# A change to a kernel

A Trainium2 kernel in Tile. Each change is traced through the code before it is run; then its result is given, and at the end why.

## The inputs

From the reference program:

~~~python
D_MODEL = 1024
BATCH = 1
SEQ = 512
DEPTH = 2
HEAD_DIM = 64
ROPE_DIMS = HEAD_DIM // 4
ROPE_THETA = 500000.0
Q_BLOCK = 128
CONV_W = 3
CONV_WIDTH = 512
DIFF_HEADS = 4
DIFF_V_DIM = 2 * HEAD_DIM
NSA_HEADS = 8
NSA_GROUPS = 2
NSA_HPG = NSA_HEADS // NSA_GROUPS
CMP_BLOCK = 32
CMP_STRIDE = 16
SEL_BLOCK = 64
SEL_TOPK = 16
N_LOCAL_SEL = 2
WINDOW = 512
PHI_HIDDEN = 128
BRANCH_WIDTH = 512
N_BRANCHES = 3
D_FF = 2816
ALPHA = (2 * DEPTH) ** 0.25
BETA = (8 * DEPTH) ** -0.25
LN_EPS = 1e-5
NEG = -1e30
BIG = 1e30
COL_SIZES = (CONV_WIDTH, CONV_WIDTH, CONV_WIDTH,
             DIFF_HEADS * 2 * HEAD_DIM, DIFF_HEADS * 2 * HEAD_DIM, DIFF_HEADS * DIFF_V_DIM,
             NSA_HEADS * HEAD_DIM, 6 * NSA_GROUPS * HEAD_DIM, N_BRANCHES * NSA_HEADS,
             N_BRANCHES * D_MODEL)
D_IN = sum(COL_SIZES)
SPLIT_POINTS = tuple(int(c) for c in np.cumsum(COL_SIZES)[:-1])
N_MIXERS = 2
N_A_LAYERS = (DEPTH + 1) // 2
N_B_LAYERS = DEPTH // 2
RMS_EPS = 1e-6
def setup_inputs(seed=0):
    out = dict(first_inputs(seed))
    for name, value in second_inputs(seed + 1).items():
        if name != "x":
            out[name + "_2"] = value
    return out
def setup_inputs(seed=0):
    import zlib
    import numpy as np
    out = dict(_drawn_inputs(seed))
    spreads = {}
    factors = {'diff_lambda': 2.957,
     'diff_subln': 6.569,
     'ffn_conv_b': 3.234,
     'a_gate_b_2': 8.0,
     'b_w1_2': 8.0,
     'b_w2_2': 8.0,
     'b_a0_2': 3.055,
     'b_a1_2': 3.023,
     'b_a2_2': 3.154,
     'b_gn_b_2': 8.0,
     'nsa_cmp_pos': 4.416,
     'a_conv_b_2': 3.256,
     'a_b_out_2': 3.48}
    for name, (base, spread) in spreads.items():
        noise = np.random.default_rng([zlib.crc32(name.encode()), seed]).standard_normal(out[name].shape)
        drawn = base * np.exp(spread * noise) if base else spread * noise
        out[name] = __import__('jax').numpy.asarray(drawn.astype(out[name].dtype))
    for name, factor in factors.items():
        out[name] = (out[name] * factor).astype(out[name].dtype)
    return out
~~~

## The kernel

This version passes the check below. Parts that the changes do not touch are left out, as marked.

~~~python
import math
from contextlib import ExitStack, contextmanager
import numpy as np
import concourse.bass as bass
import concourse.tile as tile
from concourse import mybir
F32 = mybir.dt.float32
F32R = mybir.dt.float32r
I32 = mybir.dt.int32
AF = mybir.ActivationFunctionType
OP = mybir.AluOpType
AX = mybir.AxisListType
S = 512
D = 1024
NT = 4
# ... lines 16 to 23 left out
        self.tiles, self.n = tiles, n
# ... lines 25 to 28 left out
LEADS = dict(ffn=(0, 22, 1), cross=(0, 1, 2), mlp=(0, 1, 2), lru=(8, 9))
# ... lines 30 to 57 left out
def const_cols():
# ... lines 59 to 73 left out
    for nm, a in (("cos", cs), ("sin", sn)):
        a = np.concatenate([a, a], 1).reshape(NT, 128, 16).transpose(1, 0, 2).reshape(128, 64)
        c.add(nm, a)
# ... lines 77 to 87 left out
def vec_cols(p):
# ... lines 89 to 99 left out
    for nm, src in (("lcb", "a_conv_b"), ("bin", "a_b_in"), ("gb", "a_gate_b"), ("lam", "a_lambda"), ("w0", "b_w0"),
                    ("a0", "b_a0"), ("kk", "b_k_k"), ("ka", "b_k_a"), ("rk", "b_r_k"), ("gng", "b_gn_g"), ("gnb", "b_gn_b")):
        c.add(nm, col(g(src).reshape(-1)))
# ... lines 103 to 105 left out
def layout(p):
    a = {"x": np.ascontiguousarray(p["x"][0])}
    cc, vc = const_cols(), vec_cols(p)
    a["cst"], a["vec"] = cc.array(), vc.array()
# ... lines 110 to 113 left out
        rows.append(np.concatenate([p["diff_lambda"][l].reshape(-1), np.tile(p["diff_subln"][l], 4),
                                    np.zeros(256, np.float32)]))
    for l in range(2):
        rows += [p["ln_gains_2"][l, j] for j in range(6)]
    rows += [p["a_b_out_2"][0], p["mem_norm_2"], p["b_gn_g_2"][0], p["b_gn_b_2"][0]]
    a["rows"] = np.ascontiguousarray(np.stack(rows))
    w2 = p["nsa_phi_w2"]
    a["phi2"] = np.ascontiguousarray(np.concatenate([w2, w2], 3))
    for l in range(2):
        w = p["w_in"][l]
        a[f"wq{l}"] = n_units(np.ascontiguousarray(w[:, 3072:3584][:, HP]))
        a[f"wkv{l}"] = n_units(w[:, 3584:4376], 396)
        a[f"wd{l}"] = n_units(w[:, 1536:3072])
        a[f"wa{l}"] = t_units(w[:, 0:1536])
        a[f"wg{l}"] = t_units(w[:, 4376:7448])
        a[f"wphi{l}"] = np.ascontiguousarray(
            p["nsa_phi_w1"][l].reshape(2, 2, 8, 128, 128).transpose(0, 1, 3, 2, 4)).reshape(4, 128, 1024)
        wb = p["w_branch"][l]
        wb = np.stack([wb[0], wb[1], wb[2][HP]])
        a[f"wb{l}"] = np.ascontiguousarray(
            wb.reshape(3, 4, 128, 4, 2, 128).transpose(0, 3, 2, 4, 1, 5)).reshape(12, 128, 1024)
        a[f"wo{l}"] = n_units(p["w_o"][l])
        a[f"wu{l}"] = t_units(p["ffn_w_up"][l])
        a[f"wn{l}"] = n_units(p["ffn_w_down"][l])
    g = lambda n: p[n + "_2"][0]
    a["mem"] = np.ascontiguousarray(p["mem_2"][0])
    a["cst2"] = rwkv_consts()
    a["wli"] = t_units(g("a_w_in"))
    a["wlg"] = np.ascontiguousarray(
        g("a_gate_w").reshape(8, 2, 128, 2, 128).transpose(0, 2, 3, 1, 4)).reshape(8, 128, 512)
    a["wlo"] = n_units(g("a_w_out"))
    wr = g("b_w_rkv")
    a["wrr"], a["wrk"], a["wrv"] = t_units(wr[0]), t_units(wr[1]), n_units(wr[2])
    cols = lambda w: w.reshape(8, 128, -1).transpose(1, 0, 2)
    a["wrwa"] = np.ascontiguousarray(np.concatenate([cols(g("b_w1")), cols(g("b_a1"))], 2)).reshape(1, 128, 1024)
    a["wrg1"] = np.ascontiguousarray(cols(g("b_g1"))).reshape(1, 128, 1024)
    tiles = lambda w: w.reshape(-1, 8, 128).transpose(1, 0, 2)
    a["wrl"] = np.ascontiguousarray(np.concatenate([tiles(g("b_w2")), tiles(g("b_a2"))], 1))
    a["wrg2"] = np.ascontiguousarray(tiles(g("b_g2")))
    a["wro"] = n_units(g("b_w_o"))
    for i in range(2):
        a[f"wcq{i}"] = t_units(p["c_w_q_2"][i])
        a[f"wck{i}"] = t_units(np.ascontiguousarray(p["c_w_kv_2"][i][:, :1024]))
        a[f"wcv{i}"] = n_units(np.ascontiguousarray(p["c_w_kv_2"][i][:, 1024:]))
        a[f"wco{i}"] = n_units(p["c_w_o_2"][i])
        a[f"wmu{i}"] = t_units(p["m_w_up_2"][i])
        a[f"wmd{i}"] = n_units(p["m_w_down_2"][i])
    return a, cc.off, vc.off
class Core:
    def __init__(self, ctx, tc, I, out, coff, voff):
        self.tc, self.nc, self.I, self.out = tc, tc.nc, I, out
        nc = tc.nc
        P = lambda n: ctx.enter_context(tc.tile_pool(name=n, bufs=1))
        self.gb = self.sb = P("gb")
        self.nb, self.rp, self.cfg, self.nph = None, None, {}, 0
        self.wp = P("wp")
        self.ps = ctx.enter_context(tc.tile_pool(name="ps", bufs=1, space=bass.MemoryType.PSUM))
        self.dr = ctx.enter_context(tc.tile_pool(name="dr", bufs=1, space=bass.MemoryType.DRAM))
        self.coff, self.voff, self.led, self.kvd = coff, voff, {}, {}
# ... lines 173 to 179 stand in the diff
        self.ident_r = self.sb.tile([128, 128], F32R, name="ident_r")
        self.mask_r = self.sb.tile([128, 128], F32R, name="mask_r")
        nc.scalar.activation(self.ident_r, self.ident, AF.Copy)
        nc.scalar.activation(self.mask_r, self.c("mask"), AF.Copy)
        self.hsel = self.c("hsel")
    def c(self, n):
        o, w = self.coff[n]
        return self.cst[:, o:o + w]
    def v(self, n, j=None):
        o, w = self.voff[n]
        return self.vec[:, o:o + w] if j is None else self.vec[:, o + j:o + j + 1]
    def t(self, shape, tag, bufs, dt=F32, name=None):
        return self.sb.tile(shape, dt, tag=tag, bufs=self.cfg.get(tag, bufs), name=name or tag)
    def g(self, shape, tag, bufs, dt=F32, name=None):
        return self.gb.tile(shape, dt, tag=tag, bufs=bufs, name=name or tag)
    @contextmanager
    def phase(self, which="sb", **cfg):
        old = getattr(self, which), self.cfg
        self.nph += 1
        with self.tc.tile_pool(name=f"{which}{self.nph}", bufs=1, reuse_waits="tile") as p:
            setattr(self, which, p)
            if which == "sb":
                self.cfg = cfg
            yield
            setattr(self, which, old[0])
            self.cfg = old[1]
    def late(self, ins):
        return self.tc.keep_in_program_order(ins)
    def in_turn(self, ins, prev):
        self.tc.add_manual_dep(ins.ins, prev.ins.name, NOSYNC, reason="order")
    def banks(self, n):
        return [self.bank("mm") for _ in range(min(n, 3))] + [self.bank("av") for _ in range(n - 3)]
    def bank(self, tag):
        return self.ps.tile([128, 512], F32, tag=tag, bufs={"mm": 3, "av": 1, "sc": 2, "tr": 2}[tag], name=tag)
    def row(self, i, w=1024, o=0, tag=None):
        if tag:
            t = self.t([128, w], tag, 1, name="row")
        elif self.nb is not None:
            t = self.nb.tile([128, w], F32, tag="row", bufs=3, name="row")
        else:
            t = self.t([128, w], "pp", 3, name="row")
        self.row_dma(t, i, w, o)
        return t
    def row_dma(self, t, i, w, o):
        src = self.I["rows"]
        self.late(self.nc.sync.dma_start(t, bass.AP(tensor=src.tensor, offset=src.offset + i * 1024 + o,
                                                    ap=[[0, 128], [1, w]])))
    def W(self, name, u):
        nc = self.nc
        w = self.I[name].shape[2]
        st = self.wp.tile([128, w], F32, tag="wst", bufs=2, name="wst")
        nc.sync.dma_start(st, self.I[name][u])
        hi = self.wp.tile([128, w], F32R, tag="whi", bufs=4, name="whi")
        lo = self.wp.tile([128, w], F32R, tag="wlo", bufs=3, name="wlo")
        nc.scalar.activation(hi, st, AF.Copy)
        nc.gpsimd.tensor_sub(lo, st, hi.bitcast(F32))
        return hi, lo
    def W_in(self, name, u, his, los):
        nc = self.nc
        st = self.wp.tile([128, 1024], F32, tag="wst", bufs=2, name="wst")
# ... lines 240 to 274 left out
    def lead(self, name, us, xT):
        w = [self.W(name, u) for u in us]
        pss = [self.bank("mm") for _ in us]
# ... lines 278 to 283 left out
        for u, ps in zip(us, pss):
# ... lines 285 to 289 left out
        ps = self.bank("mm")
# ... lines 291 to 295 left out
    def nmm(self, name, u0, xT, evac, cb=512, nk=8, tail=1, toks=NT, t0=0, tag="mm", side=()):
        pss = self.banks(toks) if tag == "mm" else [self.bank(tag) for _ in range(toks)]
# ... lines 298 to 323 left out
    def rsqrt(self, v, n, iters=3):
# ... lines 325 to 331 left out
        for _ in range(iters):
# ... lines 333 to 336 left out
    def rs1(self, v, n=1.0):
# ... lines 338 to 344 left out
        for _ in range(3):
# ... lines 346 to 360 left out
    def rows(self, name, n=1):
        return Rows([self.g([128, 1024], "x4", 4, name=name) for _ in range(4)], n)
    def newT(self):
        return self.big([128, KC, S], name="xTh"), self.big([128, KC, S], name="xTl")
    def pairs(self, T):
        return [(T[0][:, k, :], T[1][:, k, :]) for k in range(KC)]
    def pair(self, tag):
        return [self.t([128, S], tag, 8, F32R, n) for n in ("ph", "pl")]
    def ln_half(self, x, t, cb, st):
        if cb == 0:
            st[t] = self.g([128, 2, 6], "bst", 4)
        self.nc.vector.bn_stats(st[t][:, cb, :], x[:, t, cb * 512:cb * 512 + 512])
    def skew(self, gen=None):
        for _ in gen or ():
            pass
    def ln_fin(self, x, t, st, g, b, xT):
        nc = self.nc
        mv = self.g([128, 2], "bmv", 4)
        nc.vector.bn_aggr(mv, st[t])
        nm = self.g([128, 1], "rsq", 12)
        nc.vector.tensor_scalar(nm, mv[:, 0:1], -1.0, None, op0=OP.mult)
        ve = self.g([128, 1], "rsq", 12)
        nc.vector.tensor_scalar(ve, mv[:, 1:2], LN_EPS, None, op0=OP.add)
        hs = [x[:, t, i * 512:i * 512 + 512] for i in range(2)]
        for i in range(1 if t == NT - 1 else 2):
            nc.scalar.activation(hs[i], hs[i], AF.Identity, bias=nm)
            nc.gpsimd.tensor_mul(hs[i], hs[i], g[:, i * 512:i * 512 + 512])
        rs = self.rs1(ve)
        yield
        if t == NT - 1:
            nc.vector.scalar_tensor_tensor(hs[1], hs[1], nm, g[:, 512:1024], op0=OP.add, op1=OP.mult)
        for i in range(2):
            nc.vector.scalar_tensor_tensor(hs[i], hs[i], rs, b[:, i * 512:i * 512 + 512], op0=OP.mult, op1=OP.add)
        yield
        if xT is not None:
            self.to_T(x[:, t, :], xT, t)
    def rope(self, z, t, heads):
        nc = self.nc
        cs, sn = self.c("cos")[:, t * 16:t * 16 + 16], self.c("sin")[:, t * 16:t * 16 + 16]
        shp = list(heads.shape[:-1]) + [16]
        if len(shp) == 3:
            cb = cs.unsqueeze(1).to_broadcast(shp)
            sb = sn.unsqueeze(1).to_broadcast(shp)
        else:
            cb = cs.unsqueeze(1).unsqueeze(1).to_broadcast(shp)
            sb = sn.unsqueeze(1).unsqueeze(1).to_broadcast(shp)
        m1 = self.t(shp, "rope", 4)
        m2 = self.t(shp, "rope", 4)
        h = heads[..., 0:16]
        nc.vector.tensor_mul(m1, h, cb)
        nc.vector.tensor_mul(m2, h, sb)
        nc.vector.tensor_sub(heads[..., 0:8], m1[..., 0:8], m2[..., 8:16])
        nc.vector.tensor_add(heads[..., 8:16], m2[..., 0:8], m1[..., 8:16])
    def mixer(self, l, xT, x, xsrc):
        nc = self.nc
        merged = self.rows("merged", 2)
        zkv = self.big([128, NT, 792], F32, "zkv")
        zq = self.big([128, NT, 512], F32, "zq")
        for cb in range(2):
            def ev(t, ps, cb=cb):
                nc.scalar.activation(zkv[:, t, cb * 396:cb * 396 + 396], ps, AF.Copy)
            self.nmm(f"wkv{l}", cb * 4, xT, ev, cb=396)
        mT = self.mem_tiles(l)
# ... lines 424 to 437 stand in the diff
            o = (3 + 2 * kind) * 128
            nc.gpsimd.tensor_copy(V[kind], zkv[:, :, o:o + 128])
            ps = self.bank("tr")
            for t in range(NT):
                o = (2 + 2 * kind) * 128
                nc.tensor.transpose(ps[:, t * 128:t * 128 + 128], zkv[:, t, o:o + 128], self.ident)
            self.split(kTh[kind], kTl[kind], ps)
        kc_h = self.t([128, 2, 32], "kch", 1, F32R)
        kc_l = self.t([128, 2, 32], "kcl", 1, F32R)
        for g in range(2):
            r = slice((1 - g) * 64, (1 - g) * 64 + 64)
            for k_ in (kc_h, kc_l):
                nc.gpsimd.memset(k_[r, g, :].bitcast(F32), 0.0)
        vc = self.t([128, 128], "vc", 1)
        wphi = [[self.t([128, 512], "q", 8, name="wphi") for _ in range(4)] for _ in range(2)]
        for a in range(2):
            for c in range(4):
                self.late(nc.sync.dma_start(wphi[a][c], self.I[f"wphi{l}"][2 * a + c // 2][:, c % 2 * 512:c % 2 * 512 + 512]))
        for a in range(2):
            KK = self.t([128, 2, 528], "pp", 3, name="KK")
            nc.vector.memset(KK[:, :, 511:528], 0.0)
            ps = self.bank("tr")
            for t in range(NT):
                nc.tensor.transpose(ps[:, t * 128:t * 128 + 128], zkv[:, t, a * 128:a * 128 + 128], self.ident)
            for g in range(2):
                r = slice(64 * g, 64 * g + 64)
                nc.scalar.activation(KK[0:64, g, 0:512], ps[r], AF.Copy)
                nc.vector.tensor_copy(KK[64:128, g, 0:511], ps[r, 1:512])
            kp = self.t([128, 16, 2, 32], "pp", 3, name="kp")
            for g in range(2):
                nc.vector.tensor_tensor(
                    kp[:, :, g, :],
                    bass.AP(tensor=KK.tensor, offset=KK[:, g, :].offset,
                            ap=[KK.ap[0], [2, 16], [16, 32]]),
                    self.v(f"pos{l}{a}").unsqueeze(2).to_broadcast([128, 16, 32]), op=OP.add)
            hp = self.bank("av")
            for c in range(16):
                nc.tensor.matmul(hp[:, 0:64], wphi[a][c // 4][:, c % 4 * 128:c % 4 * 128 + 128],
                                 kp[:, c].rearrange("p g n -> p (g n)"), start=c == 0, stop=c == 15)
            w2 = self.t([128, 128], "phi2", 1)
            nc.gpsimd.dma_start(w2, self.I["phi2"][l, a])
            if a == 0:
                ht = self.t([128, 64], "ht", 1)
                nc.scalar.activation(ht, hp[:, 0:64], AF.Gelu)
                kps = self.bank("sc")
                nc.tensor.matmul(kps[:, 0:64], w2, ht, start=True, stop=True)
                for g in range(2):
                    r = slice(g * 64, g * 64 + 64)
                    self.split(kc_h[r, g], kc_l[r, g], kps[r, g * 32:g * 32 + 32])
            else:
                ht = self.t([128, 2, 4, 32], "pc", 1, name="ht2")
                for g in range(2):
                    nc.scalar.activation(
                        ht[:, g], hp[:, g * 32:g * 32 + 32].unsqueeze(1).to_broadcast([128, 4, 32]), AF.Gelu)
                vps = self.bank("sc")
                for g in range(2):
                    nc.tensor.matmul(vps[:, g * 64:g * 64 + 64], ht[:, g].rearrange("p a b -> p (a b)"),
                                     w2[:, 0:64], start=True, stop=True)
                nc.scalar.activation(vc, vps[:, 0:128], AF.Copy)
# ... lines 497 to 506 left out
        pct = [self.bank("tr") for _ in range(2)]
        for i in range(NT):
# ... lines 509 to 527 left out
            nc.vector.tensor_mul(ri, ri, gate[:, 0::3, i])
# ... lines 529 to 532 left out
        pcT = [self.t([128, S], "pt", 9, name="pcT") for _ in range(2)]
# ... lines 534 to 538 left out
        for j in range(4):
            av = self.bank("av")
            c32 = slice(j * 32, j * 32 + 32)
            for kind in range(2):
                PT = []
                for g in range(2):
# ... lines 545 to 549 left out
                    nc.vector.tensor_mul(rg, rg, gate[:, 3 * h + 1 + kind, :])
# ... lines 551 to 630 left out
        for h in range(4):
# ... lines 632 to 641 left out
            ss = self.g([128, NT], "sm4", 8)
            nc.scalar.activation(sq, av, AF.Square)
            nc.vector.tensor_reduce(ss, sq.rearrange("p (i d) -> p i d", i=4), axis=AX.X, op=OP.add)
            nc.vector.tensor_scalar(ss, ss, 1.0 / 128, LN_EPS, op0=OP.mult, op1=OP.add)
            rr = self.rsqrt(ss, NT)
# ... lines 647 to 742 left out
    def ffn(self, l, x, xT, pre=None):
# ... lines 744 to 746 left out
        def up(j):
# ... lines 748 to 759 left out
            nb = 9 if tag == "pt" else 8
            hh, hl = self.t([128, S], tag, nb, F32R, "hh"), self.t([128, S], tag, nb, F32R, "hl")
# ... lines 762 to 764 left out
        xT2 = self.newT()
        st = {}
        if pre is not None:
            work = self.workset()
        def down(gi):
            js = list(groups[gi])
            fin = gi == 2
            for cb in range(2):
                nu = len(js) // 2
                u0 = cb * 11 + js[0] // 2
                def evac(t, ps, cb=cb):
                    s = slice(cb * 512, cb * 512 + 512)
                    if gi == 0:
                        nc.vector.scalar_tensor_tensor(x[:, t, s], x[:, t, s], ALPHA, ps, op0=OP.mult, op1=OP.add)
                    else:
                        nc.vector.tensor_add(x[:, t, s], x[:, t, s], ps)
                    if fin:
                        self.ln_half(x, t, cb, st)
                        if cb == 1:
                            self.skew(fin_row(t))
                if fin and cb == 1:
                    self.tokens([hs[j] for j in js], kept, evac)
                    continue
                kept = []
                def keep(i):
                    kept.extend(self.W_in(f"wn{l}", 11 + js[0] // 2 + i, *self.halves(KEEP["ffn"][i])))
                self.nmm(f"wn{l}", u0, [hs[j] for j in js], evac, nk=len(js),
                         side=[lambda i=i: keep(i) for i in range(nu)] if fin else ())
            if fin:
                self.skew()
        def fin_row(t):
            yield from self.ln_fin(x, t, st, g, b, None if pre is not None else xT2)
            if pre is not None:
                yield from self.pre_norm(x, t, pre, work[t], xT2)
        self.lead(f"wu{l}", LEADS["ffn"], xT)
        for j in range(10):
            up(j)
        down(0)
        for j in range(10, 18):
            up(j)
        down(1)
        for j in range(18, 22):
            up(j)
        down(2)
        return x, self.pairs(xT2)
    def load_x(self):
        nc = self.nc
        x = self.rows("x")
        xT = self.newT()
        for t in range(NT):
            nc.sync.dma_start(x[:, t, :], self.I["x"][t * 128:t * 128 + 128, :])
            self.to_T(x[:, t, :], xT, t)
        return x, self.pairs(xT)
    def square(self, src, ss, i):
        j = self.nb.tile([128, 512], F32, tag="junk", bufs=1, name="junk")
        self.nc.scalar.activation(j[:, :src.shape[1]], src, AF.Square, accum_out=ss[:, i:i + 1])
    def rms(self, ss, n, eps):
        v = self.g([128, 1], "rsq", 12)
        self.nc.vector.tensor_scalar(v, ss[:, 0:1], ss[:, 1:2], n * eps, op0=OP.add, op1=OP.add)
# ... lines 824 to 830 stand in the diff
            e = nc.gpsimd if i == 0 else nc.vector
            e.tensor_mul(work[i], x[:, t, s], g[:, s])
        rs = self.rms(ss, D, RMS_EPS)
        yield
        dg = self.nb.tile([128, 128], F32, tag="dg", bufs=2, name="dg")
        nc.vector.tensor_scalar(dg, self.ident, rs, None, op0=OP.mult)
        ts = slice(t * 128, t * 128 + 128)
        for b in range(2):
            ps = self.bank("tr")
            for k in range(4):
                nc.tensor.matmul(ps[:, k * 128:k * 128 + 128], work[b][:, k * 128:k * 128 + 128], dg,
                                 start=True, stop=True)
            p3 = ps.rearrange("p (k t) -> p k t", k=4)
            if len(sink) == 2:
                self.split(sink[0][:, 4 * b:4 * b + 4, ts], sink[1][:, 4 * b:4 * b + 4, ts], p3)
            else:
                nc.scalar.activation(sink[0][:, 4 * b:4 * b + 4, ts], p3, AF.Copy)
    def post(self, x, t, work, ss):
        rs = self.rms(ss, D, RMS_EPS)
        yield
        for i in range(2):
            s = slice(i * 512, i * 512 + 512)
            self.nc.vector.scalar_tensor_tensor(x[:, t, s], work[i], rs, x[:, t, s], op0=OP.mult, op1=OP.add)
    def workset(self):
        return [[self.nb.tile([128, 512], F32, tag="work", bufs=8, name="work") for _ in range(2)] for _ in range(NT)]
    def out_proj(self, name, yT, x, post_g, pre_g, sink, bias=None, tiles=None):
        nc = self.nc
        work = self.workset()
# ... lines 859 to 865 stand in the diff
                self.square(ps, ss[t], cb)
                nc.vector.tensor_mul(work[t][cb], ps, gp[:, s])
            else:
                nc.vector.tensor_add(work[t][cb], ps, bo[:, s])
                self.square(work[t][cb], ss[t], cb)
                nc.gpsimd.tensor_mul(work[t][cb], work[t][cb], gp[:, s])
            if cb == 1:
                self.skew(fin_row(t))
        def fin_row(t):
            yield from self.post(x, t, work[t], ss[t])
            yield from self.pre_norm(x, t, gn, work[t], sink)
        if len(yT) == 2:
            for h in range(2):
                for cb in range(2):
                    self.nmm(name, 4 * cb, yT[h], lambda t, ps, cb=cb: ev(cb, t, ps), tail=1 if cb == 0 else 3,
                             toks=2, t0=2 * h)
                self.skew()
        else:
            self.two_pass(name, yT, ev, tiles)
        self.skew()
    def mem_tiles(self, i):
        nc = self.nc
        mT = [[self.t([128, 2, 256], "pt", 9, F32R, "memT") for _ in range(2)] for _ in range(4)]
        if i == 0:
            tmp = lambda n: self.t([128, 512], "tmp", 5, name=n)
            g = [tmp("row") for _ in range(2)]
            for b in range(2):
                self.row_dma(g[b], ROW_MEM, 512, b * 512)
            for t in range(2):
                ss = self.g([128, 2], "rsq", 12)
                w = []
                junk = self.t([128, 512], "pt", 9, name="junk")
                for b in range(2):
                    w.append(tmp("mem"))
                    nc.sync.dma_start(w[b], self.I["mem"][t * 128:t * 128 + 128, b * 512:b * 512 + 512])
                    nc.scalar.activation(junk, w[b], AF.Square, accum_out=ss[:, b:b + 1])
                rs = self.rms(ss, D, RMS_EPS)
                for b in range(2):
                    nc.vector.scalar_tensor_tensor(w[b], w[b], rs, g[b], op0=OP.mult, op1=OP.mult)
                    ps = self.bank("tr")
                    for k in range(4):
                        nc.tensor.transpose(ps[:, k * 128:k * 128 + 128], w[b][:, k * 128:k * 128 + 128], self.ident)
                    p3 = ps.rearrange("p (k t) -> p k t", k=4)
                    for k2 in range(2):
                        m = mT[2 * b + k2]
                        ts = slice(t * 128, t * 128 + 128)
                        self.split(m[0][:, :, ts], m[1][:, :, ts], p3[:, 2 * k2:2 * k2 + 2, :])
            self.memd = self.dr.tile([8, 128, 512], F32, name="memd")
        for a in range(8):
            v = mT[a // 2][a % 2].rearrange("p k t -> p (k t)").bitcast(F32)
            if i == 0:
                nc.sync.dma_start(self.memd[a], v)
            else:
                nc.sync.dma_start(v, self.memd[a])
        return [(mT[k // 2][0][:, k % 2], mT[k // 2][1][:, k % 2]) for k in range(8)]
    def mem_proj(self, i, mk):
        nc = self.nc
        tmp = lambda n: self.t([128, 512], "tmp", 5, name=n)
        kd = self.dr.tile([128, KC, 256], F32, name=f"kd{i}")
# ... lines 925 to 956 left out
        self.lead(f"wcq{i}", LEADS["cross"], xT)
        for m in range(8):
            ps = self.tmm(f"wcq{i}", m, xT)
            qs.append(self.pair("qqqqkkkk"[m]))
            self.split(qs[m][0], qs[m][1], ps, 1.0 / 16)
            if 2 <= m < 6:
                self.mem_split(kv, m - 2)
        o = []
        for h in range(4):
            P = self.t([128, NT, 256], "pp", 3, name="Pc")
            mx = self.g([128, NT], "sm4", 8)
            rs = self.g([128, NT], "sm4", 8)
            for t in range(NT):
                ts = slice(t * 128, t * 128 + 128)
                sc = self.bank("sc")
                for c in range(2):
                    m = 2 * h + c
                    self.mm3(sc[:, :256], qs[m][0][:, ts], qs[m][1][:, ts], kT[:, 0, m, :], kT[:, 1, m, :],
                             c == 0, c == 1)
                nc.vector.tensor_reduce(mx[:, t:t + 1], sc[:, :256], axis=AX.X, op=OP.max, negate=True)
                nc.scalar.activation(P[:, t, :], sc[:, :256], AF.Exp, bias=mx[:, t:t + 1], accum_out=rs[:, t:t + 1])
            ri = self.g([128, NT], "sm4", 8)
            nc.vector.reciprocal(ri, rs)
            for t in range(NT):
                nc.vector.tensor_scalar(P[:, t, :], P[:, t, :], ri[:, t:t + 1], None, op0=OP.mult)
            PT = []
            for kc in range(2):
                ps = self.bank("tr")
                for t in range(NT):
                    nc.tensor.transpose(ps[:, t * 128:t * 128 + 128], P[:, t, kc * 128:kc * 128 + 128], self.ident)
                PT.append(self.pair("pt"))
                self.split(PT[kc][0], PT[kc][1], ps)
            for c in range(2):
                m = 2 * h + c
                s = slice(m * 128, m * 128 + 128)
                ps = self.bank("mm")
                for kc in range(2):
                    self.mm3(ps, V[:, 0, kc, s], V[:, 1, kc, s], PT[kc][0], PT[kc][1], kc == 0, kc == 1)
                o.append(self.pair("qqqqkkkk"[m]))
                self.split(o[m][0], o[m][1], ps)
        T2 = self.newT()
        hold = []
        def tiles(i):
            if i % 2 == 0:
                hold.append(self.big([128, 2, 2, 1024], name="wres"))
            a = hold[-1][:, i % 2]
            return [a[:, 0]], [a[:, 1]]
        self.out_proj(f"wco{i}", o, x, post_g, pre_g, T2, tiles=[lambda i=i: tiles(i) for i in range(4)])
        return self.pairs(T2)
    def mlp(self, i, x, xT, post_g, pre_g, sink):
        nc = self.nc
        ends = [6, 12, 18, 22, 26, 32]
        groups = [range(a, b) for a, b in zip([0] + ends, ends)]
        hs = {}
        def up(j):
            ps = self.tmm(f"wmu{i}", j, xT)
            r = self.t([128, 512], "tmp", 5, name="relu")
            nc.scalar.activation(r, ps, AF.Relu)
            nc.vector.tensor_mul(r, r, ps)
# ... lines 1016 to 1022 stand in the diff
            sink.append(self.big([128, KC, S], F32, "hn"))
        def down(gi):
            js = list(groups[gi])
            fin = gi == len(groups) - 1
            nu = len(js) // 2
            for cb in range(2):
                def evac(t, ps, cb=cb):
                    if gi == 0:
                        nc.scalar.activation(work[t][cb], ps, AF.Copy)
                    else:
                        nc.vector.tensor_add(work[t][cb], work[t][cb], ps)
                    if fin:
                        self.square(work[t][cb], ss[t], cb)
                        nc.gpsimd.tensor_mul(work[t][cb], work[t][cb], gp[:, cb * 512:cb * 512 + 512])
                    if fin and cb == 1:
                        self.skew(fin_row(t))
                if fin and cb == 1:
                    self.tokens([hs[j] for j in js], kept, evac)
                    continue
                kept = []
                def keep(a):
                    kept.extend(self.W_in(f"wmd{i}", 16 + js[0] // 2 + a, *self.halves(KEEP["mlp"][a])))
                self.nmm(f"wmd{i}", cb * 16 + js[0] // 2, [hs[j] for j in js], evac, nk=len(js),
                         side=[lambda a=a: keep(a) for a in range(nu)] if fin else ())
            if fin:
                self.skew()
        def fin_row(t):
            yield from self.post(x, t, work[t], ss[t])
            if sink:
                yield from self.pre_norm(x, t, gn, work[t], sink)
            else:
                nc.sync.dma_start(self.out[t * 128:t * 128 + 128, :], x[:, t, :])
        self.lead(f"wmu{i}", LEADS["mlp"], xT)
        done = 0
        for gi, g in enumerate(groups):
            for j in range(done, min(g[-1] + 3, 32)):
                up(j)
            done = min(g[-1] + 3, 32)
            down(gi)
    def rglru(self, x, xT):
        nc = self.nc
        lam = self.v("lam")
        z = self.t([128, 8], "sm8", 8)
        s = self.t([128, 8], "sm8", 8)
        s2 = self.t([128, 8], "sm8", 8)
        p = self.t([128, 8], "sm8", 8)
        nc.vector.tensor_scalar(z, lam, -1.0, None, op0=OP.mult)
        nc.vector.tensor_max(s, z, lam)
        nc.scalar.activation(s, s, AF.Exp, scale=-1.0)
        nc.vector.tensor_scalar(p, s, 2.0, None, op0=OP.add)
        nc.vector.reciprocal(p, p)
        nc.vector.tensor_mul(s, s, p)
        nc.vector.tensor_mul(s2, s, s)
        nc.vector.tensor_scalar(p, s2, 1.0 / 17, 1.0 / 15, op0=OP.mult, op1=OP.add)
        nc.vector.tensor_mul(p, p, s2)
        for c in (13, 11, 9, 7, 5, 3):
            nc.vector.scalar_tensor_tensor(p, p, 1.0 / c, s2, op0=OP.add, op1=OP.mult)
        nc.vector.scalar_tensor_tensor(p, p, 1.0, s, op0=OP.add, op1=OP.mult)
        nc.vector.tensor_scalar(z, z, 0.0, None, op0=OP.max)
        sp = self.t([128, 8], "lru", 4)
        nc.vector.scalar_tensor_tensor(sp, p, 2.0, z, op0=OP.mult, op1=OP.add)
        m4 = self.t([128, 8], "lru", 4)
        p2 = self.t([128, 8], "lru", 4)
        nc.vector.tensor_scalar(m4, sp, -4.0, None, op0=OP.mult)
        nc.vector.tensor_scalar(p2, sp, 2.0, None, op0=OP.mult)
        hb = self.t([128, 16], "lru", 4)
        nc.vector.tensor_scalar(hb, self.v("gb"), 0.5, None, op0=OP.mult)
        yT = self.newT()
        self.lead("wli", LEADS["lru"], xT)
        tmp = lambda nm: self.t([128, 512], "tmp", 5, name=nm)
# ... lines 1093 to 1103 left out
                    nc.vector.scalar_tensor_tensor(cv[:, d:], u[:, :512 - d], self.v(f"lc{3 - d}", m), cv[:, d:],
                                                   op0=OP.mult, op1=OP.add)
                conv.append(cv)
                cs.append(self.pair("k"))
                self.split(cs[c][0], cs[c][1], cv)
            st[h] = conv, cs
        conv_in(0)
        last = None
        for h in range(4):
            if h < 3:
                conv_in(h + 1)
            conv, cs = st[h]
            gts = {}
            act = []
            for g in range(2):
                hi, lo = self.W("wlg", 4 * g + h)
                for c in range(2):
                    m = 2 * h + c
                    ps = self.bank("sc")
                    for k in range(2):
                        sl = slice((2 * c + k) * 128, (2 * c + k) * 128 + 128)
                        self.mm3(ps, hi[:, sl], lo[:, sl], cs[k][0], cs[k][1], k == 0, k == 1)
                    gt = self.t([128, 512], "pt", 9, name="gt")
                    act.append(nc.scalar.activation(gt, ps, AF.Tanh, scale=0.5, bias=hb[:, 8 * g + m:8 * g + m + 1]))
                    gts[g, c] = gt
            if last is not None:
                for a in act:
                    self.in_turn(a, last)
            aa, sqs = [], []
            for c in range(2):
                m = 2 * h + c
                a = self.t([128, 512], "q", 8, name="a")
                sq = tmp("sq")
                act.append(nc.scalar.activation(a, gts[0, c], AF.Exp, scale=m4[:, m:m + 1], bias=m4[:, m:m + 1]))
                act.append(nc.scalar.activation(sq, gts[0, c], AF.Tanh, scale=p2[:, m:m + 1], bias=p2[:, m:m + 1]))
                aa.append(a)
                sqs.append(sq)
            for c in range(2):
                last = nc.scalar.activation(sqs[c], sqs[c], AF.Sqrt)
                for a in act:
                    self.in_turn(last, a)
                act = [last]
            for c in range(2):
                m = 2 * h + c
                a, sq = aa[c], sqs[c]
                nc.vector.scalar_tensor_tensor(sq, a, 1.0, sq, op0=OP.add, op1=OP.mult)
                nc.vector.scalar_tensor_tensor(gts[1, c], gts[1, c], 1.0, conv[c], op0=OP.add, op1=OP.mult)
                nc.gpsimd.tensor_mul(sq, sq, gts[1, c])
                hh = self.t([128, 512], "q", 8, name="h")
                nc.vector.tensor_tensor_scan(hh, a, sq, 0.0, op0=OP.mult, op1=OP.add)
                ps = self.tmm("wli", m, xT)
                y = tmp("y")
                ins = nc.scalar.activation(y, ps, AF.Gelu_apprx_tanh, bias=self.v("bin", m))
                self.in_turn(ins, last)
                last = ins
                nc.vector.tensor_mul(hh, hh, y)
                self.split(yT[0][:, m, :], yT[1][:, m, :], hh, 0.5)
        T2 = self.newT()
        self.out_proj("wlo", self.pairs(yT), x, ROW_G + 1, ROW_G + 2, T2, bias=ROW_BOUT,
                      tiles=[lambda g=g: self.halves(g) for g in (["k"] * 4, ["k"] * 4, ["pt"] * 4, ["q"] * 4)])
# ... lines 1164 to 1170 stand in the diff
        K["off"] = cst[:, 384:416]
# ... lines 1172 to 1180 stand in the diff
        ma, dd = four("MA"), four("D")
        K["M"], K["A"] = ([ma[:, (2 * j + i) * 256:(2 * j + i + 1) * 256] for i in range(2)] for j in range(2))
        K["D"] = [dd[:, i * 512:i * 512 + 512].rearrange("p (u s) -> p u s", u=16) for i in range(2)]
        nc.gpsimd.memset(dd, 0.0)
        K["wa"], K["g"] = ([a[:, 0:512], a[:, 512:1024]] for a in (four("wa", F32R), four("hg", F32R)))
        K["tmp"] = self.t([128, 64], "itmp", 1)
        iv = K["iv"] = self.t([128, 256], "iv", 1)
        b = [self.big([128, KC, S], F32R, f"mx{i}") for i in range(3)]
        b3 = hn.rearrange("p k s -> p (k s)")
        q = lambda a, i, n: a[:, i * 512:(i + n) * 512]
        E = [self.t([128, 2048], "wse", 2) for _ in range(2)]
        K["SB"] = [[self.t([128, 64], "SB", 16) for _ in range(2)] for _ in range(8)]
        def mix(j, k):
            m = self.t([128, 512], "ea", 4, name="mix")
            nc.scalar.activation(m, hn[:, k, :], AF.Copy, scale=om[:, 8 * j + k:8 * j + k + 1])
            nc.vector.scalar_tensor_tensor(m[:, 1:], hn[:, k, :S - 1], self.v(f"mu{j}", k), m[:, 1:],
                                           op0=OP.mult, op1=OP.add)
            return m
        def mixT(j, out, ks, a, o):
            for i, k in enumerate(ks):
                m = mix(j, k)
                out.append((a[:, o + 2 * i, :], a[:, o + 2 * i + 1, :]))
                self.split(*out[-1], m)
        def raw(name):
            w = self.wp.tile([128, 1024], F32, tag="wst", bufs=2, name="wraw")
            nc.sync.dma_start(w, self.I[name][0])
            return w
        K["kr"] = [[self.rp.tile([128, 2, 256], F32, tag="rk", bufs=16, name="kr") for _ in range(8)]
                   for _ in range(2)]
        def evac(m, i, ps):
            for h in range(2):
                nc.scalar.activation(K["kr"][h][m][:, i, :], ps[:, h * 256:h * 256 + 256], AF.Copy)
        mk, mr, mv = [], [], []
        mixT(2, mk, range(4), b[0], 0)
        mixT(2, mk, range(4, 8), b[1], 0)
        ss = self.bank("sc")
        self.lead_k("wrk", range(3), mk)
        w = raw("wrwa")
        hid = self.bank("av")
        for m in range(8):
            ps = self.tmm("wrk", m, mk)
            evac(m, 0, ps)
            sq = self.t([128, 512], "ksq", 2)
            nc.scalar.activation(sq, ps, AF.Square, scale=self.v("kk", m))
            for h in range(2):
                nc.tensor.matmul(ss[64 * h:64 * h + 64, 0:256], sel(m), sq[:, h * 256:h * 256 + 256],
                                 start=m == 0, stop=m == 7)
            for k in range(2 * m - 6, 2 * m - 4) if 3 <= m <= 6 else ():
                for h, j in ((0, 1), (1, 4)):
                    nc.tensor.matmul(hid[64 * h:64 * h + 64], w[:, k * 128 + 64 * h:k * 128 + 64 * h + 64],
                                     mix(j, k), start=k == 0, stop=k == 7)
            if m == 3:
                mixT(0, mr, range(4), b[2], 0)
        f = self.t([128, S], "ea", 4, name="hidf")
        nc.scalar.activation(f[0:64], hid[0:64], AF.Tanh)
        nc.scalar.activation(f[64:128], hid[64:128], AF.Copy)
        self.split(K["wa"][0], K["wa"][1], f)
        mixT(0, mr, range(4, 8), b[0], 0)
        sv = self.t([128, 256], "eb", 4, name="sv")
        nc.vector.tensor_scalar(sv, ss[:, 0:256], 1e-30, None, op0=OP.max)
# ... lines 1241 to 1263 left out
        ps = self.bank("mm")
# ... lines 1265 to 1267 left out
        nc.scalar.activation(f, ps, AF.Tanh, scale=0.5)
# ... lines 1269 to 1283 left out
        oT = [[None] * 8 for _ in range(2)]
# ... lines 1285 to 1315 left out
    def lead_k(self, name, us, xT):
        w = [self.W(name, u) for u in us]
        pss = [self.bank("mm") for _ in us]
# ... lines 1319 to 1322 left out
        for u, ps in zip(us, pss):
            self.led[name, u] = ps
    def rsqrt_w(self, y, v):
# ... lines 1326 to 1328 left out
        for _ in range(3):
# ... lines 1330 to 1339 left out
    def rwkv_prep(self, c, h, after):
        nc, K = self.nc, self.rk
        mm = nc.tensor.matmul
        cc = lambda nm: K[nm][:, c:c + 1]
# ... lines 1344 to 1355 left out
        ps = self.bank("sc")
# ... lines 1357 to 1386 left out
        nc, K = self.nc, self.rk
# ... lines 1388 to 1410 left out
        nc, K = self.nc, self.rk
# ... lines 1412 to 1419 left out
        tmp = K["tmp"]
# ... lines 1421 to 1436 left out
    def rwkv_inverse2(self, u, sts):
        nc, K = self.nc, self.rk
# ... lines 1439 to 1457 left out
        for i in range(16):
            for r, _ in hf:
                mm(p3[r, i], X[r, i], Z1[r, i], start=True, stop=True)
        for i in range(16):
            for r, _ in quads:
                mm(p2[r, i], Z1[r, i], X[r, i], start=True, stop=True)
        a11 = self.t([128, 16, 32], "ksq", 2, name="A11")
        for r, _ in hf:
# ... lines 1466 to 1479 left out
    def rwkv_steps(self, u, sts):
        nc, K = self.nc, self.rk
        h, c0 = u // 2, u % 2 * 4
        banks, last_mm = [self.bank("mm") for _ in range(2)], {}
# ... lines 1484 to 1531 left out
    def rwkv_post(self, q0, h, sts):
        nc, K = self.nc, self.rk
        b4 = lambda ap: ap.unsqueeze(2).to_broadcast([128, 4, 64])
        f = lambda nm: self.t([128, 256], "eb", 4, name=nm)
# ... lines 1536 to 1549 left out
        for i, s in enumerate(sts):
# ... lines 1551 to 1566 left out
            oT = self.rp.tile([128, 2, 256], F32R, tag="rk", bufs=16, name="oT")
# ... lines 1568 to 1572 left out
def build(tc, I, out, coff, voff, stop=None, start=None):
    with ExitStack() as ctx:
# ... lines 1575 to 1582 left out
        for l in (range(2) if start is None else ()):
# ... lines 1584 to 1587 left out
            if l == 1:
                nbs.enter_context(k.phase("nb"))
# ... lines 1590 to 1612 left out
        if start != "xc0":
            with nbs:
                if start == "x1":
                    nbs.enter_context(k.phase("nb"))
# ... lines 1617 to 1628 left out
        else:
            with k.phase("nb"):
# ... lines 1631 to 1635 left out
        with k.phase("rp"):
            with k.phase():
                x, oT = k.rwkv(x, hn, spill)
            with k.phase("nb"):
# ... lines 1640 to 1642 left out
        with k.phase("nb"):
# ... lines 1644 to 1660 left out
~~~

## The check

Each version is built for the chip and then run in the instruction-level simulator with its race detector on. The run must end, and the outputs must be finite and agree with the reference within bounds. A version can fail by a data race, a semaphore race, a deadlock, NaN or inf, wrong values, a read of memory that it has not written, or a refusal by the build. The simulator fills memory that was never written with NaN and refuses most reads of bytes that still belong to an earlier tile. Tile gives a tile its slot at its first write; tiles of one tag take their slots in the order in which the code first writes them, while other ready work may be reordered; a deadlock over slots is found when the kernel is built.

## Change 1, to the kernel above

~~~diff
--- before.py
+++ after.py
@@ -173,7 +173,8 @@
         nco = sum(n for _, n in coff.values())
         nve = sum(n for _, n in voff.values())
         self.cst = self.gb.tile([128, nco], F32, name="cst")
-        self.vec = self.sb.tile([128, nve], F32, name="vec")
+        self.vec = self.sb.tile([128, nve + 24], F32, name="vec")[:, :nve]
+        self.gates = [self.gb.tile([128, n], F32, name="gates") for n in (24 * NT, 24, 24)]
         nc.sync.dma_start(self.cst, I["cst"])
         nc.gpsimd.dma_start(self.vec, I["vec"])
         self.ident = self.c("ident")
@@ -424,14 +425,14 @@
         def evq(t, ps):
             nc.scalar.activation(zq[:, t, :], ps, AF.Copy)
         self.nmm(f"wq{l}", 0, xT, evq)
-        gate = self.t([128, 24, NT], "gate", 1)
+        gate = self.gates[0].rearrange("p (g t) -> p g t", t=NT)
         kTh = [self.t([128, S], "k", 8, F32R, "kTh") for _ in range(2)]
         kTl = [self.t([128, S], "k", 8, F32R, "kTl") for _ in range(2)]
         V = [self.t([128, NT, 128], "k", 8, name="V") for _ in range(2)]
         for t in range(NT):
             z6 = zkv[:, t, 0:768].rearrange("p (k g d) -> p k g d", k=6, g=2)
             self.rope(zkv, t, z6[:, 0::2])
-            gt = self.t([128, 24], "gt", 2)
+            gt = self.gates[1 + t % 2]
             nc.scalar.activation(gt, zkv[:, t, 768:792], AF.Tanh, scale=0.5)
             nc.vector.tensor_scalar(gate[:, :, t], gt, 0.5, 0.5, op0=OP.mult, op1=OP.add)
         for kind in range(2):
@@ -824,7 +825,7 @@
         return self.rs1(v, n)
     def pre_norm(self, x, t, g, work, sink):
         nc = self.nc
-        ss = self.nb.tile([128, 2], F32, tag="ss2", bufs=10, name="ss")
+        ss = self.nb.tile([128, 2], F32, tag="ss2", bufs=16, name="ss")
         for i in range(2):
             s = slice(i * 512, i * 512 + 512)
             self.square(x[:, t, s], ss, i)
@@ -859,7 +860,7 @@
         gp = self.row(post_g)
         gn = self.row(pre_g) if pre_g is not None else None
         bo = self.row(bias) if bias is not None else None
-        ss = [self.nb.tile([128, 2], F32, tag="ss2", bufs=10, name="ss") for _ in range(NT)]
+        ss = [self.nb.tile([128, 2], F32, tag="ss2", bufs=16, name="ss") for _ in range(NT)]
         def ev(cb, t, ps):
             s = slice(cb * 512, cb * 512 + 512)
             if bo is None:
@@ -1016,7 +1017,7 @@
             hs[j] = self.pair("qk"[j % 2])
             self.split(hs[j][0], hs[j][1], r)
         work = self.workset()
-        ss = [self.nb.tile([128, 2], F32, tag="ss2", bufs=10, name="ss") for _ in range(NT)]
+        ss = [self.nb.tile([128, 2], F32, tag="ss2", bufs=16, name="ss") for _ in range(NT)]
         gp = self.row(post_g)
         gn = self.row(pre_g) if pre_g is not None else None
         if sink == []:
@@ -1164,7 +1165,7 @@
         return self.pairs(T2)
     def rwkv(self, x, hn, xsrc):
         nc = self.nc
-        cst = self.t([128, 496], "cst2", 1)
+        cst = self.t([128, 512], "cst2", 1)[:, :496]
         nc.gpsimd.dma_start(cst, self.I["cst2"])
         K = self.rk = {}
         K["scan"], K["gmask"] = cst[:, 0:256], cst[:, 256:384]
@@ -1172,9 +1173,9 @@
         sel = lambda m: cst[:, 430 - 2 * m:494 - 2 * m]
         for nm, src, a, b in (("w0h", "w0", 0.5, 0.0), ("a0h", "a0", 0.5, 0.0), ("nkk", "kk", -1.0, 0.0),
                               ("ka1", "ka", 0.5, 0.0), ("ka2", "ka", -0.5, 1.0)):
-            K[nm] = self.t([128, 8], "lru", 5)
+            K[nm] = self.t([128, 8], "lru", 8)
             nc.vector.tensor_scalar(K[nm], self.v(src), a, b, op0=OP.mult, op1=OP.add)
-        om = self.t([128, 48], "om", 1)
+        om = self.t([128, 64], "om", 1)[:, :48]
         o = self.voff["mu0"][0]
         nc.vector.tensor_scalar(om, self.vec[:, o:o + 48], -1.0, 1.0, op0=OP.mult, op1=OP.add)
         four = lambda name, dt=F32: self.g([128, 1024], "x4", 4, dt, name)
~~~

### Trace

1. The hunks in order.
   - Constructor: `self.vec` becomes the first `nve` columns of a tile 24 columns wider. `self.gates` allocates three `gb` tiles in a list comprehension, all with `name="gates"`, widths 96, 24 and 24, with no `tag` and no `bufs`; the pool has `bufs=1`.
   - `mixer`: `gate` becomes a rearranged view of `self.gates[0]`; `gt` becomes `self.gates[1 + t % 2]`. The tags "gate" and "gt" disappear from here.
   - `pre_norm`, `out_proj`, `mlp`: tag "ss2" goes from 10 to 16 slots in `nb`.
   - `rwkv`: `cst` is a 496-column view of a 512-column tile; "lru" goes from 5 to 8 slots; `om` is a 48-column view of a 64-column tile.

2. `self.vec`. The load is `nc.gpsimd.dma_start(self.vec, I["vec"])`. The left side is now an access pattern [128, nve] of a tile with row nve+24, and the source is [128, nve]. The shapes match. `v()` slices `self.vec[:, o:o + w]` with o+w at most nve, so the 24 unwritten columns are never named. `om` reads `self.vec[:, o:o + 48]`, inside "mu0" and its followers, as before. Does any code use an attribute a view lacks, such as a tile-only method? The printed uses are slicing alone, and slices of slices occur throughout (`self.c("cos")[:, ...]`). This place closes.

3. `self.gates`: which tag do the three tiles get? The printed `self.t` and `self.g` pass both `tag` and `name`. Other calls in the constructor pass only a name: `self.ident_r = self.sb.tile([128, 128], F32R, name="ident_r")`, `name="mask_r"`, `name="cst"`, `name="vec"`. `cst` and `vec` live for the whole kernel in a pool with one slot per tag. They can do so only if each has its own tag, so without `tag` the tag follows the name given (or the variable assigned). In the comprehension the name is "gates" for all three, and an assigned variable, if used, is likewise one for all three trips. So the three tiles share one tag, with `bufs=1`, sized to the largest: 96 columns, 384 bytes.

4. Does one slot serve three tiles? The first writes decide the slot. In `mixer`, at t = 0, `gt = self.gates[1]`, and `nc.scalar.activation(gt, zkv[:, 0, 768:792], AF.Tanh, scale=0.5)` writes it: gates[1] takes the slot. The next line, `nc.vector.tensor_scalar(gate[:, :, 0], gt, 0.5, 0.5, ...)`, reads gates[1] and makes the first write of gates[0]. For that write gates[0] needs the slot, which becomes free only when gates[1] is released, after all accessors of gates[1].

5. Who are the accessors of gates[1]? The `tensor_scalar` itself is one, as its input, and so are the t = 2 activation and `tensor_scalar`. So the `tensor_scalar` at t = 0 waits for a slot whose release depends on that same instruction. The release can never come first. That is a cycle of length one. At t = 1, gates[2] needs the same slot too: its first write is the activation at t = 1, and the release of gates[1] lies behind t = 2, which in turn lies behind the write of gate at t = 0.

6. Could a tile allocated without an explicit tag be given a fresh slot per call instead? The other constructor tiles differ in both name and variable, so they do not separate the two readings by themselves. Two other untagged places help a little: `self.memd = self.dr.tile([8, 128, 512], F32, name="memd")` is one call, and `kd = self.dr.tile([128, KC, 256], F32, name=f"kd{i}")` in `mem_proj` is called per i and puts the index into the name. Both live in `dr` with `bufs=1`. A variable-only tag would give kd0 and kd1 one tag; the formatted name makes them distinct, which fits a tag taken from the name. The rule that tiles of a default tag share slots ("loop tiles auto-share") points the same way for a list comprehension.

7. `gate` view: `self.gates[0].rearrange("p (g t) -> p g t", t=NT)` gives [128, 24, 4] from 96 columns, the old shape. `gate[:, :, t]` steps by 4 elements, as before. Readers `gate[:, 0::3, i]` and `gate[:, 3 * h + 1 + kind, :]` index the same dimensions. The four trips write t = 0 to 3, so every element is written before the readers. With separate slots, layer 1 would overwrite layer 0's gate after its readers under tracked dependencies, and `gt` at t = 2 would follow the read at t = 0. Shapes and values are therefore sound; only the slots are in question.

8. "ss2": 10 to 16 slots at all three places, the same number, so the tag is consistent among printed lines. Each tile is [128, 2]; growth is six small slots. Within the tag, more slots only loosen waits. `rms` reads both columns, each written by `square` through `accum_out`. This closes.

9. `rwkv`: `cst` is read at `384:416`, `0:256`, `256:384` and in `sel(m)` from 430-2m to 494-2m; with m = 0 the end is 494, with m = 7 it runs from 416 to 480. All are below 496, which the DMA from `cst2` fills. `om` is written over 48 columns and read at 8*j+k, at most 47. "lru" at 8 holds five K tiles of 8 columns; the phase in which `rglru` uses "lru" with 4 is a different call, and the passing file had 4 beside 5, so the two counts stand in separate pools; printed `build` opens `with k.phase():` freshly around `k.rwkv`. Space growth: 64 bytes for `cst`, 64 for `om`, at most a few hundred for padded small slots.

10. Weighing. Steps 2, 7, 8 and 9 close with values intact. Step 5 leaves a certain cycle on every schedule: the instruction that first writes gates[0] reads gates[1], both behind one slot of one tag. It is met while the kernel is built, before any simulated instruction, so no stale read or wrong value can come first. The remaining doubt is the tag rule for an untagged tile with a repeated name. The forecast is a deadlock over slots.

Verdict before the run: it deadlocks (chance of passing: 7 in 100).

### Result

The version deadlocked.

~~~text
DeadlockException: Deadlock detected!
Tile gates_68 (needed by I-652, InstTensorScalarPtr from kernel.py::437) is waiting for a slot of tag 'gates' (without tag= or offset=, a tile's tag is its name) of pool 'gb' (bufs=1); all of that tag's slots are held by gates_69.
Tile pc_901 (needed by I-902, InstTensorTensor from kernel.py::519) is waiting for a slot of tag 'pc' (without tag= or offset=, a tile's tag is its name) of pool 'sb1' (bufs=1); all of that tag's slots are held by pc_872.
Tile sc_946 (needed by I-947, InstMatmult from kernel.py::266) is waiting for a slot of tag 'sc' (without tag= or offset=, a tile's tag is its name) of pool 'ps' (bufs=2); all of that tag's slots are held by sc_888, sc_917.
Tile sig_2879 (needed by I-2880, InstActivation from kernel.py::690) is waiting for a slot of tag 'tmp' of pool 'sb1' (bufs=5); all of that tag's slots are held by sig_2846, tmp_2467, tmp_2570, tmp_2673, tmp_2776.
Tile wlo_2984 (needed by I-2986, InstTensorTensor from kernel.py::236) is waiting for a slot of tag 'wlo' (without tag= or offset=, a tile's tag is its name) of pool 'wp' (bufs=3); all of that tag's slots are held by wlo_2884, wlo_2918, wlo_2951.
Tile wst_3048 (needed by I-3049, InstDMACopy from kernel.py::232) is waiting for a slot of tag 'wst' (without tag= or offset=, a tile's tag is its name) of pool 'wp' (bufs=2); all of that tag's slots are held by wst_2981, wst_3015.
Tile whi_3017 (needed by I-3019, InstActivation from kernel.py::235) is waiting for a slot of tag 'whi' (without tag= or offset=, a tile's tag is its name) of pool 'wp' (bufs=4); all of that tag's slots are held by whi_2883, whi_2917, whi_2950, whi_2983.
If the tiles on a line above must be live at the same time, raise bufs= for their tag or give some of them another tag.
  line 1658, in kernel: with tile.TileContext(nc, schedule_with_timeline_sim=True) as tc:
~~~

## Trying a fix

Step 5 found this fault, on the tag that step 3 derived. The message's first line ties to it: gates_68 is `self.gates[0]`, needed by the `tensor_scalar` I-652, and gates_69, `self.gates[1]`, holds the one slot of tag 'gates' in pool 'gb'. Three tiles need three tags.

~~~diff
--- before.py
+++ after.py
@@ -175,5 +175,5 @@
         self.cst = self.gb.tile([128, nco], F32, name="cst")
         self.vec = self.sb.tile([128, nve + 24], F32, name="vec")[:, :nve]
-        self.gates = [self.gb.tile([128, n], F32, name="gates") for n in (24 * NT, 24, 24)]
+        self.gates = [self.gb.tile([128, n], F32, name=f"gates{i}") for i, n in enumerate((24 * NT, 24, 24))]
         nc.sync.dma_start(self.cst, I["cst"])
         nc.gpsimd.dma_start(self.vec, I["vec"])
~~~

The names gates0, gates1 and gates2 give three tags of one slot each, so the first write of `gate` no longer waits for the tile it reads. The later lines of the message likely follow from that stall. Two more slots in `gb` cost at most a few hundred bytes per partition, beside the wider views and the raised counts. The left-out total of SBUF space is the main doubt, then a second fault that the deadlock hid. Chance of passing: 85 in 100.

The patched version passed the check.

The run confirms the cause and shows no second fault; the patched version was not run on a chip. The patch cures the fault for the check and gives up no part of the change. "Three tiles need three tags" is too strong: one tag with `bufs=3` would also give three slots. No run tested the "ss2", "lru" or wider-view hunks alone.

## Why change 1 failed

The message states the rule: without `tag=` or `offset=`, a tile's tag is its name. An instruction that reads one tile and first writes another needs a slot for each, since the slot of the tile it reads comes free only after that instruction. Before the change `gate` had tag "gate" with one slot and `gt` had tag "gt" with two, so the write never waited for the tile it read.

On a chip. The build stops while the instructions are being ordered, so no program exists and nothing reaches a chip.

The trace in hindsight. The forecast was right. Steps 3 to 5 decided it. Step 6 was left as a doubt, with "The remaining doubt is the tag rule" in step 10; the message settles it, since the tag is the name. Step 3's alternative, "or the variable assigned", is settled the same way. Step 9's separate pools for the "lru" counts are borne out by printed lines: `phase` opens a new pool, and the printed `with k.phase():` in `build` holds `x, oT = k.rwkv(x, hn, spill)` alone; the patched version keeps that hunk and passes. Step 7's gate shapes stand in the patched version too: the first tile still has 96 columns, rearranged to [128, 24, 4].

To carry over. When a change makes several tiles under one name without `tag=` or `offset=`, in a comprehension or elsewhere in one pool, count those live at the same time against the `bufs` of that tag: they share a tag, and an instruction that reads one while first writing another needs a slot for each.
